# A change to a kernel

A Trainium2 kernel in raw Bass. Each change is traced through the code before it is run; then its result is given, and at the end why.

## The inputs

From the reference program:

~~~python
D_MODEL = 1024
BATCH = 1
SEQ = 512
DEPTH = 1
MIX_WIDTH = D_MODEL
DA_HEADS = 4
DA_QK_DIM = 64
DA_V_DIM = 2 * DA_QK_DIM
DA_WIDTH = DA_HEADS * DA_V_DIM
RET_HEADS = 4
RET_QK_DIM = 64
RET_V_DIM = 2 * RET_QK_DIM
RET_WIDTH = RET_HEADS * RET_V_DIM
Q_BLOCK = 128
RET_CHUNK = 128
EPS = 1e-6
DA_Q_COLS = DA_HEADS * 2 * DA_QK_DIM
DA_K_COLS = DA_HEADS * 2 * DA_QK_DIM
DA_V_COLS = DA_WIDTH
DA_G_COLS = DA_WIDTH
RET_Q_COLS = RET_HEADS * RET_QK_DIM
RET_K_COLS = RET_HEADS * RET_QK_DIM
RET_V_COLS = RET_WIDTH
RET_G_COLS = RET_WIDTH
IN_WIDTH = DA_Q_COLS + DA_K_COLS + DA_V_COLS + DA_G_COLS + RET_Q_COLS + RET_K_COLS + RET_V_COLS + RET_G_COLS
CONV_WIDTH = D_MODEL
CONV_K = 3
N_Q_HEADS = 16
N_KV_HEADS = 4
HEAD_DIM = 64
ATTN_WIDTH = N_Q_HEADS * HEAD_DIM
KV_WIDTH = N_KV_HEADS * HEAD_DIM
WINDOW = 128
BLOCK = 128
N_BRANCHES = 2
NEG_INF = -1e30
IN_COLS = sum(IN_SIZES)
SPLIT_POINTS = tuple(int(c) for c in np.cumsum(IN_SIZES)[:-1])
_drawn_inputs = setup_inputs
def setup_inputs(seed=0):
    out = dict(first_inputs(seed))
    for name, value in second_inputs(seed + 1).items():
        if name != "x":
            out[name + "_2"] = value
    return out
def setup_inputs(seed=0):
    import zlib
    import numpy as np
    out = dict(_drawn_inputs(seed))
    spreads = {}
    factors = {'norm_w': 3.102,
     'q_norm_w': 8.0,
     'k_norm_w': 8.0,
     'lambda_q1': 64.0,
     'lambda_q2': 3.71,
     'lambda_k2': 5.695,
     'subln_w': 8.0,
     'q_norm_g_2': 39.417,
     'k_norm_g_2': 33.595,
     'sinks_2': 64.0,
     'gate_b_2': 64.0,
     'norm_g_2': 3.589}
    for name, (base, spread) in spreads.items():
        noise = np.random.default_rng([zlib.crc32(name.encode()), seed]).standard_normal(out[name].shape)
        drawn = base * np.exp(spread * noise) if base else spread * noise
        out[name] = __import__('jax').numpy.asarray(drawn.astype(out[name].dtype))
    for name, factor in factors.items():
        out[name] = (out[name] * factor).astype(out[name].dtype)
    return out
~~~

## The kernel

This version passes the check below. Parts that the changes do not touch are left out, as marked.

~~~python
from contextlib import ExitStack
import concourse.bass as bass
from concourse import mybir
F32 = mybir.dt.float32
F32R = mybir.dt.float32r
I32 = mybir.dt.int32
ALU = mybir.AluOpType
ACT = mybir.ActivationFunctionType
AXX = mybir.AxisListType.X
P = 128
S = 512
ST = S // P
D = 1024
KC = D // P
EPS = 1e-6
# ... lines 16 to 18 left out
DA_HEADS = 4
# ... lines 20 to 92 left out
            (NAT, [("w_out", 0)]), (NAT, [("w_out", 512)]),
            (NAT, [("w_in_2", K2)]), (NAT, [("w_in_2", Q2)]), (NAT, [("w_in_2", Q2 + 512)]),
            (TRA, [("w_in_2", Z2 + P * j) for j in range(4)]),
            (TRA, [("w_in_2", Z2 + 512 + P * j) for j in range(4)])][u]
    if u < U_COUT:
        t = u - U_CONV
        return TRA, [("w_in_2", c + P * t) for c in (CV, CC, CB, CZ)]
    return TRA, [("w_conv_out_2", P * (4 * (u - U_COUT) + j)) for j in range(4)]
UNIT = [unit_columns(u) for u in range(UNITS)]
NATURAL_BEFORE = [sum(UNIT[v][0] == NAT for v in range(u)) for u in range(UNITS)]
# ... lines 103 to 109 stand in the diff
SO_SUM_AT = (AOUT - 4, AOUT - 3, AOUT - 3, AOUT - 2)
SO_HI_AT = ((AOUT - 1, 0), (AOUT - 1, 1), (AOUT, 0), (AOUT, 1))
SO_LOW_AT = ((AOUT, 0), (AOUT, 1), (AOUT + 1, 1), (AOUT + 2, 1))
XS_HOOKS = (7, 7, 8, 9)
XD_HOOKS = (10, 11, 12, 13, 14, 15, 16, 18)
TURNS = [("KT", U_Q, 0, 3), ("QT", U_V, 0, 4), ("KT2", U_Q20, 0, 3), ("QT2", U_Q21, 0, 3), ("QT2", U_Z0, 4, 4)]
def steps_after(n, half):
    out = []
    i = 2 * n + half
    if i == 0:
        out.append(("XT", 2))
# ... lines 121 to 141 left out
    for kind, unit, first, later in TURNS:
        j = 2 * (n - 4 * unit) + half - later
        if 0 <= j < 4:
            out.append((kind, first + j))
    i = 2 * (n - 4 * U_KV) + half
    out += [("XS", s) for s in range(ST) if XS_HOOKS[s] == i]
    if i in XD_HOOKS:
        out.append(("XD", XD_HOOKS.index(i)))
    if (n, half) == (4 * U_RQK + 1, 0):
        out.append(("DECAYS", 0))
# ... lines 152 to 157 stand in the diff
        out.append(("TW", g - 2))
    if 0 <= g < DA_STEPS:
        out.append(("S", g))
    if 1 <= g < DA_STEPS + 1:
        out.append(("W", g - 1))
    if 3 <= g < DA_STEPS + 3 and g % ST == (ST - 1 + 3) % ST:
        out.append(("AN", (g - 3) // ST))
# ... lines 165 to 173 stand in the diff
            out += [("KV", h), ("RS", h)]
        if 1 <= h < RET_HEADS + 1:
            out.append(("RA", h - 1))
    finals = {21: 0, 22: 1, 23: 2, 25: 3, 27: 4, 29: 5, 32: 6, 34: 7}
    if g in finals:
        out.append(("F", finals[g]))
    if g - 1 in finals:
        out.append(("FL", finals[g - 1]))
    if g in RET_NORMS:
        out.append(("RB", RET_NORMS.index(g)))
# ... lines 184 to 219 left out
def build(nc, a):
    with ExitStack() as ctx:
        def sb(name, shape, dt=F32, stack=ctx):
            return stack.enter_context(nc.sbuf_tensor(name, shape, dt))
        def sem(name):
            return ctx.enter_context(nc.semaphore(name))
# ... lines 226 to 250 left out
        rs_v = sb("rs_v", [P, 32]); rs_y = sb("rs_y", [P, 32]); rs_t = sb("rs_t", [P, 32])
# ... lines 252 to 263 left out
        one = ExitStack()
        scoring = ExitStack()
        q_stack = sb("q_stack", [P, 2 * DA_HEADS, S], F32R, stack=scoring)
        scoring.close()
        rk_own = sb("rk_own", [P, RET_HEADS, S], stack=one)
        q_decT = sb("q_decT", [P, RET_HEADS, S], stack=one)
# ... lines 270 to 272 left out
        va = sb("va", [P, ST, 512], stack=one)
        rqk = sb("rqk", [P, ST, 512], stack=one)
        prob = sb("prob", [P, 2, 2, S], stack=one)
# ... lines 276 to 278 left out
        rqT = sb("rqT", [P, 2, S], stack=one)
        sq = sb("sq", [P, S], stack=one)
        th = sb("th", [P, S], stack=one)
        rs_row_1 = sb("rs_row_1", [P, S], stack=one)
        o_raw = sb("o_raw", [P, 4, ST, P], stack=one)
        vr = sb("vr", [P, ST, 512], stack=one)
        gT = sb("gT", [P, KC, S], stack=one)
        mix_hi = sb("mix_hi", [P, KC, S], F32R, stack=one)
        mix_lo = sb("mix_lo", [P, KC, S], F32R, stack=one)
        k_hi2, k_lo2 = mix_hi, mix_lo
        table = sb("table", [P, 2, TAB], stack=one)
        diff = sb("diff", [P, TAB], stack=one)
        k_decay = sb("k_decay", [P, ST, RET_HEADS, 2, HD], stack=one)
        dmat = sb("dmat", [P, RET_HEADS, P], stack=one)
        decays = sb("decays", [P, 2, RET_HEADS, P], stack=one)
        lam_s = sb("lam_s", [P, 2], stack=one); lam_e = sb("lam_e", [P, 2], stack=one); neg_lam = sb("neg_lam", [P, 1], stack=one)
        first_use = sb("first_use", [P, 1], stack=one)
        lam_j = sb("lam_j", [P, HD], stack=one)
# ... lines 297 to 302 stand in the diff
        rec = sb("rec", [P, 8, 2], stack=one); lam_rec = sb("lam_rec", [P, 2, 1], stack=one)
        one.close()
        stage = prob[:].rearrange("p a b s -> p (a b) s")
        two = ExitStack()
        x1 = sb("x1", [P, ST, D], stack=two)
        gating = ExitStack()
        gT2 = sb("gT2", [P, KC, S], stack=gating)
        gating.close()
        part = sb("part", [P, KC, S], stack=two)
        convolved = ExitStack()
# ... lines 313 to 434 left out
        def halves(c):
            return (slice(0, HD), slice(HD, P))[::1 - 2 * c]
# ... lines 437 to 442 left out
        score = ctx.enter_context(nc.psum_tensor("score", [P, 2, S], F32))
# ... lines 444 to 469 left out
        dec_abs = sem("dec_abs"); dec_exp = sem("dec_exp")
        lam_sum = sem("lam_sum"); lam_exp = sem("lam_exp")
        weights_ready = sem("weights_ready")
        sq_done = sem("sq_done"); sq_used = sem("sq_used")
        heads_done = sem("heads_done")
        qk_hi_done = sem("qk_hi_done")
        qk2_hi_done = sem("qk2_hi_done")
        t_done = sem("t_done"); t_free = sem("t_free")
        scores_done = sem("scores_done"); score_read = sem("score_read")
        neg_max = sem("neg_max"); exp_done = sem("exp_done"); weight_done = sem("weight_done")
# ... lines 480 to 486 stand in the diff
        th_done = sem("th_done"); mix_hi_done = sem("mix_hi_done"); mixed = sem("mixed")
        scores2 = sem("scores2"); score2_copied = sem("score2_copied"); score2_read = sem("score2_read"); neg_max2 = sem("neg_max2")
        exp2_done = sem("exp2_done"); weight2_done = sem("weight2_done")
        rec2_done = sem("rec2_done")
        v2_hi_done = sem("v2_hi_done"); pT_done = sem("pT_done"); pT_hi_done = sem("pT_hi_done"); pT_split = sem("pT_split")
        av2_done = sem("av2_done")
        o2_low = sem("o2_low")
        o2_summed = sem("o2_summed")
        o2_gated = sem("o2_gated")
        o2_split = sem("o2_split"); yc_done = sem("yc_done"); merged = sem("merged")
        cv_zero = sem("cv_zero")
        act_chain = sem("act_chain"); dve_chain = sem("dve_chain"); pool_chain = sem("pool_chain")
# ... lines 499 to 537 left out
        def _(sp):
# ... lines 539 to 559 left out
            for i in range(1, 4):
                cols_i = slice(256 * i, 256 * i + 256)
# ... lines 562 to 579 left out
            def load_x_again(i):
                if i == 0:
                    sp.wait_ge(av_done, DA_STEPS + RET_HEADS)
                h, pair = divmod(i, 2)
                tiles, columns = slice(2 * pair, 2 * pair + 2), slice(512 * h, 512 * h + 512)
                sp.dma_start(x1[:, tiles, columns],
                             a["x"][0, 256 * pair:256 * pair + 256, columns].rearrange("(t p) d -> p t d", p=P)).then_inc(x_again[h], 16)
# ... lines 587 to 604 left out
                    sp.dma_start(a["out"][0, t * P:(t + 1) * P, col * 512:(col + 1) * 512],
                                 x1[:, t, col * 512:(col + 1) * 512]).then_inc(out_written, 16)
            sp.wait_ge(out_written, 16 * 2 * ST)
        @block.gpsimd
        def _(pool):
            pool.memset(ident[:], 0.0).then_inc(pool_chain, 1)
            pool.wait_ge(pool_chain, 1)
            pool.affine_select(out=ident[:], in_=ident[:], compare_op=ALU.not_equal, fill=1.0, base=0,
                               pattern=[[-1, P]], channel_multiplier=1).then_inc(setup, 1)
            pool.iota(table[:, 0, :].bitcast(I32), pattern=[[1, TAB]], base=-CENTRE, channel_multiplier=-1).then_inc(setup, 1)
# ... lines 615 to 624 stand in the diff
                raw, hi, _ = ring(n)
# ... lines 626 to 631 stand in the diff
                    blocks = blocks[:1]
                pool.wait_ge(pT_hi_done, m + 1)
                if m:
                    pool.wait_ge(av2_done, m)
                for c, (op, base, pattern, step) in enumerate(blocks):
                    pool.affine_select(out=pT_hi[:, c, :, :], in_=pT[:, 0, :, :], compare_op=op, fill=0.0,
                                       base=base, pattern=pattern, channel_multiplier=step)
                pool.wait_ge(pT_done, m + 1)
                for c, (op, base, pattern, step) in enumerate(blocks):
                    last = pool.affine_select(out=pT_lo[:, c, :, :], in_=pT[:, 1, :, :], compare_op=op, fill=0.0,
# ... lines 642 to 673 left out
            pool.wait_ge(raw_landed[0], 16)
            pool.tensor_scalar(w_hi[:, 0, 512:D], w_raw[:, 0, 512:D], 1.0, 1.0, ALU.mult, ALU.mult).then_inc(hi_done, 1)
            for n in range(1, SLOTS - 1):
                round_piece(n)
            for n in range(GATES):
                for half in range(2):
                    if half == 1:
                        for m in ROUNDED_AT.get(n, ()):
                            if not AOUT <= m < COUT:
                                round_piece(m)
# ... lines 684 to 689 stand in the diff
                    if SO_SUM_AT[i] == n:
                        attended_sum(i)
                if n in SUM_AT:
                    gather(SUM_AT.index(n))
            for m in ROUNDED_AT[GATES]:
                round_piece(m)
            for n in LOW_BY_DMA:
                gather_low(n)
        @block.scalar
        def _(act):
# ... lines 700 to 702 left out
            def done(ins):
                chain[0] += 1
                ins.then_inc(act_chain, 1)
                act.wait_ge(act_chain, chain[0])
            def take_xt(m):
# ... lines 708 to 711 left out
                act.activation(x_raw[b][0][:, c, :], xt_banks[c % 4], ACT.Copy, scale=norm_cols[:, m:m + 1]).then_inc(xt_hi_done, 1)
# ... lines 713 to 718 left out
            act.activation(first_use[:], ident[:, 0:1], ACT.Copy)
# ... lines 720 to 728 left out
            def distance_table(h):
                act.activation(table[:, h % 2, :], diff[:], ACT.Abs, scale=2.0 ** (-8.0 * (h + 1) / DA_HEADS)).then_inc(distance_done, 1)
            def round_out(n):
                raw, hi, _ = ring(n)
                act.wait_ge(raw_landed[slot_of(n)], 16 * landings(n))
                wait_room(act, n)
                act.activation(hi, raw, ACT.Copy).then_inc(out_hi_done, 1)
            def round_block(n):
                raw, hi, _ = ring(n)
                act.wait_ge(raw_landed[slot_of(n)], 16 * landings(n))
                wait_room(act, n)
                act.activation(hi, raw, ACT.Copy).then_inc(block_hi_done, 1)
                if n in LOW_BY_DMA:
                    act.wait_ge(block_hi_done, n - ROUNDED_BY_ACT + 1)
                    act.activation(ring(n)[2], hi.bitcast(F32), ACT.Copy, scale=-1.0).then_inc(minus_done, 1)
            def take_first(c):
# ... lines 745 to 748 left out
                act.activation(u_sum, gate_banks[7 * c % 8], ACT.Copy).then_inc(u_copied, 1)
            def take_first_out(pair):
# ... lines 751 to 754 left out
                act.activation(u_sum, out_bank(7 * pair), ACT.Copy).then_inc(out_first, 1)
            def take_tanh(c, r):
                act.wait_ge(combined, 7 * c + COMBINED[(S4, A22)[r]])
                for h in range(2):
                    for g in range(2):
                        t = KC * g + c + 4 * h
                        x = logit[:, r, h, g, :]
                        last = act.activation(x, x, ACT.Tanh, bias=half_b[:, t:t + 1], scale=0.5 - h)
                last.then_inc(logits_done, 1)
            def round_merged(c, r):
                act.wait_ge(gated, 6 * c + 3 * r + 3)
                act.activation(pair_of(m_hi, c, r)[:, r:2, :], pair_of(part, c, r)[:, r:2, :], ACT.Copy).then_inc(m_hi_done, 1)
            def gate_step(x):
# ... lines 768 to 784 left out
                if PRODUCTS + 1 <= x < PRODUCTS + 3:
                    for k in (2 * (x - PRODUCTS - 1), 2 * (x - PRODUCTS - 1) + 1):
                        act.wait_ge(s_summed, k + 1)
                        for t in (k, k + 4):
                            act.activation(s_hi[:, t, :], part[:, t, :], ACT.Copy).then_inc(s_hi_done, 1)
            last_tanh = ()
            def take_low(m):
# ... lines 792 to 794 left out
                for odd in range(2):
                    act.activation(o2_sum[odd * HD:(odd + 1) * HD, :, :], o2_heads(slice(HD, P), odd), ACT.Copy).then_inc(o2_low, 1)
            def take_retention(m):
                act.wait_ge(rt_done, m + 1)
                if m == 0:
                    act.wait_ge(halves_set, 4)
                if m == 2:
                    act.wait_ge(av_done, DA_STEPS)
                if m < 2:
                    for c in range(2):
                        last = act.activation(rk_own[:, 2 * m + c, :], score[:, m % 2, :], ACT.Copy, scale=half_of[:, c:c + 1])
                else:
                    last = act.activation(rqT[:, m - 2, :], score[:, m % 2, :], ACT.Copy)
                last.then_inc(rt_free, 1)
            for n in range(PIECES):
                for half in range(2):
                    for kind, m in STEPS[(n, half)]:
                        if kind == "RT":
                            take_retention(m)
                    for u, j in tiles_done(n, half):
# ... lines 815 to 818 left out
                        if u in (U_K, U_Q):
# ... lines 820 to 824 left out
                            act.activation(stage[:, j, :], b, ACT.Copy, scale=rs_x[:, 0, j:j + 1]).then_inc(evacuated[j], 1)
                        elif u == U_V:
                            act.wait_ge(t_done, T_USE[("KT", 3)] + 1)
                            act.activation(va[:, j, :], b, ACT.Copy, scale=rs_x[:, 0, j:j + 1]).then_inc(evacuated[j], 1)
                        elif u == U_RQK:
                            act.wait_ge(t_done, T_USE[("KT", 3)] + 1)
                            act.activation(rqk[:, j, 0:256], b[:, 0:256], ACT.Copy, scale=rs_x[:, 0, j:j + 1])
                            act.activation(rqk[:, j, 256:512], b[:, 256:512], ACT.Copy, scale=rs_k[:, j:j + 1]).then_inc(evacuated[j], 1)
                        elif u == U_RV:
                            act.activation(vr[:, j, :], b, ACT.Copy, scale=rs_x[:, 0, j:j + 1]).then_inc(evacuated[j], 1)
                        elif u in (U_GA, U_GR):
# ... lines 836 to 839 left out
                            act.activation(th[:], gT[:, g, :], ACT.Tanh, scale=0.5).then_inc(th_done, 1)
                        elif u in (U_O0, U_O1):
# ... lines 842 to 845 left out
                            act.activation(sq[:], x1[:, j, h * 512:(h + 1) * 512], ACT.Square,
                                           accum_out=ssq_half[:, j, h:h + 1]).then_inc(ssq_done, 1)
                        elif u == U_KV:
                            act.wait_ge(rs_done, 2)
                            done(act.activation(stage2[:, j, 0:256], b[:, 0:256], ACT.Copy, scale=rs_x[:, 1, j:j + 1]))
                            act.activation(v2[:, j, :, 0, :],
                                                b[:, 256:512].rearrange("p (h d) -> p h d", h=KV_HEADS),
                                                ACT.Copy, scale=rs_x[:, 1, j:j + 1]).then_inc(v2_hi_done, 1)
                            square(sq2[:, 0:256], stage2[:, j, 0:256])
                        elif u in (U_Q20, U_Q21):
# ... lines 856 to 858 left out
                            act.activation(held[:, j, :], b, ACT.Copy, scale=rs_x[:, 1, j:j + 1]).then_inc(evacuated[j], 1)
                            wait_evacuated(act, u, j)
                            square(sq2[:], held[:, j, :])
                        elif U_CONV <= u < U_COUT and j == 0:
                            if u > U_CONV:
                                wait_evacuated(act, u - 1, 1)
                            act.activation(vt[:], b, ACT.Copy).then_inc(evacuated[0], 1)
                        else:
                            if u >= U_COUT:
                                t = 4 * (u - U_COUT) + j
                                act.wait_ge(out_combined, OUT_PIECES)
                                act.activation(part[:, t, :], b, ACT.Copy, scale=0.5).then_inc(evacuated[j], 1)
# ... lines 871 to 876 left out
                            act.activation(th2[:], b, ACT.Tanh, scale=0.5).then_inc(th_done, 1)
                    if n == FINAL + 2 * A11 + 1:
                        wait_block(act, A11, half)
                        act.wait_ge(combined, 7 * PAIRS)
                        act.activation((th2, acc)[half][:], block_banks[0][half], ACT.Copy).then_inc(p1_copied, 1)
                    if n >= GATES and half == 1:
                        gate_step(n - GATES)
                    if (n, half) in SO_HI_AT:
                        product, after_sums = ((S2, 3), (S1, 1), (S4, 4), (S3, 2))[SO_HI_AT.index((n, half))]
                        act.wait_ge(so_summed, after_sums)
                        act.activation(sum_of_attended(product)[0], raw_sum(product), ACT.Copy).then_inc(so_hi_done, 1)
# ... lines 888 to 892 left out
                    if half == 1 and COUT + 2 <= n < COUT + 6:
                        q = n - COUT - 2
                        act.wait_ge(sx_summed, (4, 6, 8, 10)[q])
                        act.activation(quarter(sx_hi, *SX_AT[q]), quarter(sx, *SX_AT[q]), ACT.Copy).then_inc(sx_hi_done, 1)
                    if (n, half) in ((4 * U_K + 3, 1), (4 * U_Q + 3, 1)):
                        for j in range(ST):
                            wait_evacuated(act, n // 4, j)
                            square((sq, th)[j % 2][:], stage[:, j, :], 2)
                    for kind, m in STEPS[(n, half)]:
# ... lines 902 to 906 left out
                        elif kind == "RS_ROW":
                            act.wait_ge(rs_turned, m + 1)
                            act.activation(rs_row_1[:], bank_o[:], ACT.Copy).then_inc(rs_row_done, 1)
                        elif kind == "XS":
                            act.wait_ge(rs_done, 2)
                            act.activation(xs[:, :, m * P:(m + 1) * P], x1[:, m, :].rearrange("p (k d) -> p k d", k=KC),
                                           ACT.Copy, scale=rs_x[:, 1, m:m + 1]).then_inc(xs_done, 1)
                        elif kind == "XD":
                            act.wait_ge(xd_done, m + 1)
                            act.activation(xt_hi[:, m, :], xd_banks[m % 3], ACT.Copy, scale=norm_cols[:, KC + m:KC + m + 1]).then_inc(xd_hi_done, 1)
                        elif kind == "PARAMS":
                            act.wait_ge(dec_abs, 1)
                            act.activation(dec_e[:], dec_a[:], ACT.Exp, scale=-1.0).then_inc(dec_exp, 1)
                            act.wait_ge(lam_sum, 1)
                            act.activation(lam_e[:], lam_s[:], ACT.Exp).then_inc(lam_exp, 1)
                        elif kind == "KT":
# ... lines 923 to 925 left out
                            for mp in range(2):
                                here, there = halves(mp)
                                for r in (here, there):
                                    last = act.activation(k_hi2[r, 2 * m + mp, :], turn_banks[m % 2][here, :], ACT.Copy, scale=kw[here, :])
                                last.then_inc(qk_hi_done, 1)
                        elif kind == "QT":
                            act.wait_ge(t_done, T_USE[(kind, m)] + 1)
                            for mp in range(2):
                                here, _ = halves(mp)
                                act.activation(q_stack[here, 2 * m + mp, :], bank_t[here, :], ACT.Copy, scale=qws[here, :]).then_inc(qk_hi_done, 1)
                        elif kind == "TW":
# ... lines 937 to 939 left out
                            act.activation(wT[:, m % 2, :], bank_t[:], ACT.Copy).then_inc(t_free, 1)
                        elif kind == "S":
# ... lines 942 to 946 left out
                            if m % ST == 0 and ST <= m < DA_STEPS - ST:
                                distance_table(m // ST + 1)
                        elif kind == "RA" or kind == "AV" and m % ST == ST - 1:
                            h = m // ST if kind == "AV" else DA_HEADS + m
                            act.wait_ge(av_done, m + 1 if kind == "AV" else DA_STEPS + m + 1)
                            if h >= 4:
                                act.wait_ge(t_done, T_USE[("F", h - 4)] + 1)
                            o = o_raw[:, h % 4, :, :].rearrange("p i v -> p (i v)")
                            if kind == "AV":
                                for i in range(ST):
                                    last = act.activation(o_raw[:, h, i, :], bank_o[:, i * P:(i + 1) * P], ACT.Copy,
                                                          scale=rec[:, (m - m % ST + i) % 8, 0:1])
                                last.then_inc(o_free, 1)
                            else:
# ... lines 961 to 966 stand in the diff
                        elif kind == "KT2":
                            act.wait_ge(t_done, T_USE[(kind, m)] + 1)
                            act.activation(k2_hi[:, m, :], bank_t[:], ACT.Copy, scale=k2w).then_inc(qk2_hi_done, 1)
                        elif kind == "QT2":
                            act.wait_ge(t_done, T_USE[(kind, m)] + 1)
                            for c in range(2):
                                here, _ = halves(c)
                                act.activation(q2(2 * m + c)[here, :, :], bank_t[here, :].rearrange("p (s q) -> p s q", s=ST),
                                               ACT.Copy, scale=q2ws[here, :]).then_inc(qk2_hi_done, 1)
                        elif kind == "S2":
                            if m >= KV_HEADS:
                                act.wait_ge(scores2, m + 1)
                                act.wait_ge(t_done, T_USE[("TP", m - 2)] + 1)
                                act.activation(own_scores(prob2[:, m % 2, :, 0:P]), two_keys(1), ACT.Copy).then_inc(score2_copied, 1)
# ... lines 981 to 987 left out
                        elif kind == "W2":
                            act.wait_ge(rec2_done, m + 1)
                            for r in range(GROUP):
                                last = act.activation(prob2[:, m % 2, r, 0:P], prob2[:, m % 2, r, 0:P], ACT.Copy, scale=rec2[:, m % 4, r:r + 1])
# ... lines 992 to 994 left out
                        elif kind == "OS":
                            act.wait_ge(o2_gated, WIN_STEPS)
                            tokens = slice(0, 256 if m < 4 else S)
                            act.activation(o2_hi[:, m, tokens], gT2[:, m, tokens], ACT.Copy).then_inc(o2_hi_done, 1)
                        elif kind == "TP":
# ... lines 1000 to 1002 left out
                            act.activation(pT[:, 0, :, :], bank_t[:].rearrange("p (r x) -> p r x", r=GROUP), ACT.Copy).then_inc(pT_hi_done, 1)
# ... lines 1004 to 1009 left out
                        act.wait_ge(decay_arg, 1)
                        act.activation(ret_c[:], ret_c[:], ACT.Exp).then_inc(decay_done, 1)
                    if (n, half) == (4 * U_RQK + 2 + RET_HEADS, 0):
                        act.wait_ge(decay_arg, 1 + RET_HEADS)
                        act.activation(dmat[:], dmat[:], ACT.Exp).then_inc(decay_done, 1)
                        act.activation(decays[:], decays[:], ACT.Exp).then_inc(decay_done, 1)
        @block.vector
        def _(dve):
            chain = [0]
            def done(ins):
# ... lines 1020 to 1034 stand in the diff
                dve.scalar_tensor_tensor(out=x_raw[b][1][:, c, :], in0=xt_banks[c % 4], scalar=norm_cols[:, m:m + 1],
                                         in1=x_raw[b][0][:, c, :].bitcast(F32), op0=ALU.mult, op1=ALU.subtract).then_inc(xt_split, 1)
            def split_piece(n):
                if AOUT <= n < COUT:
                    dve.wait_ge(out_hi_done, n - AOUT + 1)
                elif n < ROUNDED_BY_ACT:
                    dve.wait_ge(hi_done, n + 1 - (OUT_PIECES if n >= COUT else 0))
                else:
                    dve.wait_ge(block_hi_done, n - ROUNDED_BY_ACT + 1)
                raw, hi, lo = ring(n)
                dve.tensor_tensor(lo, raw, hi.bitcast(F32), ALU.subtract).then_inc(w_split, 1)
            dve.memset(sq[:], 0.0).then_inc(warm_ready, 1)
# ... lines 1047 to 1089 left out
            def prepare_decays():
                dve.wait_ge(diff_done, 1)
                minus_p = diff[:, CENTRE:CENTRE + 1]
                for c in range(2):
                    here, there = halves(c)
                    dve.memset(half_of[here, c:c + 1], 1.0).then_inc(halves_set, 1)
                    dve.memset(half_of[there, c:c + 1], 0.0).then_inc(halves_set, 1)
# ... lines 1097 to 1114 left out
            def head_sums(dst, buf, heads):
                sums[0] += 1
                dve.wait_ge(sq_done, sums[0])
                dve.tensor_reduce(dst, buf.rearrange("p (h d) -> p h d", h=heads), AXX, ALU.add).then_inc(sq_used, 1)
# ... lines 1119 to 1122 left out
            def take_tiles(n, half):
                for u, j in tiles_done(n, half):
                    b = bank(u, j)
                    if u in (U_K, U_Q, U_KV, U_Q20, U_Q21):
                        heads = 4 if u == U_KV else 8
                        st, buf = (stage, sq) if u < U_KV else (stage3 if u == U_Q21 else stage2, sq2)
# ... lines 1129 to 1133 left out
                        for i in {0: (), 1: (), 2: (0, 1, 2), 3: (3,)}[j] if u in (U_K, U_Q) else (j,):
                            src = th if u in (U_K, U_Q) and i % 2 else buf
                            head_sums(rs_v[:, heads * i:heads * i + heads], src[:, 0:heads * HD], heads)
                        if j == 3:
                            dve.wait_ge(sq_used, sums[0])
                            rsqrt(4 * heads, HD)
                            for s in range(ST):
                                y = rs_y[:, heads * s:heads * s + heads]
                                src = st[:, s, 0:heads * HD].rearrange("p (h d) -> p h d", h=heads)
                                if u == U_K:
                                    dve.tensor_tensor(k_heads[:, s, :].rearrange("p (h d) -> p h d", h=heads), src,
                                                      y.unsqueeze(2).broadcast_to([P, heads, HD]), ALU.mult).then_inc(heads_done, 1)
                                elif u == U_KV:
                                    dst = k_dup[:, s, :]
                                    dve.tensor_tensor(
                                        dst.rearrange("p (h c d) -> p h c d", h=heads, c=2),
                                        src.unsqueeze(2).broadcast_to([P, heads, 2, HD]),
                                        y.unsqueeze(2).unsqueeze(3).broadcast_to([P, heads, 2, HD]), ALU.mult).then_inc(heads_done, 1)
                                else:
                                    dve.tensor_tensor(src, src, y.unsqueeze(2).broadcast_to([P, heads, HD]),
# ... lines 1154 to 1229 left out
            def input_sums(q):
                x = [[[quarter(t, row, col).bitcast(F32) for t in (xt_hi, xt_lo)] for col in range(2)] for row in range(2)]
                s1, s2, s4, s3 = (quarter(sx, *at) for at in SX_AT)
                def add(out, one, other, op):
                    dve.tensor_tensor(out, one, other, op).then_inc(sx_summed, 1)
                    sx_count[0] += 1
                    dve.wait_ge(sx_summed, sx_count[0])
                def minus(out, one, other):
                    dve.scalar_tensor_tensor(out=out, in0=one, scalar=-1.0, in1=other, op0=ALU.mult, op1=ALU.subtract).then_inc(sx_summed, 1)
# ... lines 1239 to 1300 left out
            def gate_step(x):
                c, i = divmod(x, 7)
                ended = c - 1 if 0 < c <= PAIRS else None
                if i == 0 and ended is not None:
# ... lines 1305 to 1307 left out
                if i == 1 and ended is not None:
                    merged_low(ended, 1)
                if i == 2 and ended is not None:
# ... lines 1311 to 1332 left out
            def add_blocks(product, s):
# ... lines 1334 to 1339 left out
                def add(i, out, one, other, op=ALU.add):
                    if added(product, s, i) > 1:
                        dve.wait_ge(x_added, added(product, s, i) - 1)
                    dve.tensor_tensor(out, one, other, op).then_inc(x_added, 1)
# ... lines 1344 to 1363 left out
            def take_steps(n, half):
                for kind, m in STEPS[(n, half)]:
                    if kind == "XT":
                        take_xt_low(m)
                    elif kind == "RS_X":
                        dve.wait_ge(ssq_done, ST + 2 * ST * m)
                        if m == 0:
                            done(dve.tensor_copy(rs_v[:, 0:ST], ssq[:]))
                        else:
                            done(dve.tensor_tensor(rs_v[:, 0:ST], ssq_half[:, :, 0], ssq_half[:, :, 1], ALU.add))
                        rsqrt(ST, D)
                        if m == 0:
                            dve.tensor_scalar(rs_k[:], rs_y[:, 0:ST], QK_SCALE, None, ALU.mult)
                        dve.tensor_copy(rs_x[:, m, :], rs_y[:, 0:ST]).then_inc(rs_done, 1)
                        if m == 0:
                            dve.memset(ones, 1.0)
                            dve.tensor_tensor(diag.rearrange("p (s r) -> p s r", s=ST), ident[:].unsqueeze(1).broadcast_to([P, ST, P]),
                                              rs_y[:, 0:ST].unsqueeze(2).broadcast_to([P, ST, P]), ALU.mult).then_inc(diag_done, 1)
# ... lines 1382 to 1392 left out
                    elif kind in ("KT", "QT"):
                        for mp in range(2):
                            here, there = halves(mp)
                            dve.wait_ge(qk_hi_done, 2 * T_USE[(kind, m)] + mp + 1)
                            dst, high, scale = (k_lo2, k_hi2, kw) if kind == "KT" else (q_stack, q_stack, qws)
                            b = turn_banks[m % 2 if kind == "KT" else 0]
                            for r in ((here, there) if kind == "KT" else (there,)):
                                low = dve.scalar_tensor_tensor(out=dst[r, 2 * m + mp, :], in0=b[here, :], scalar=scale[here, :],
# ... lines 1401 to 1443 left out
                        dve.scalar_tensor_tensor(out=prob[:, sl, 0, :], in0=prob[:, sl, 1, :], scalar=lam_rec[:, sl, 0:1],
                                                 in1=prob[:, sl, 0, :], op0=ALU.mult, op1=ALU.add).then_inc(weight_done, 1)
                    elif kind == "RN":
                        dve.wait_ge(decay_done, 1)
                        if m == 0:
                            for j in range(ST):
                                wait_evacuated(dve, U_RQK, j)
                        dve.tensor_tensor(k_decay[:, :, :, m, :], rqk[:, :, 256:512].rearrange("p s (h d) -> p s h d", h=RET_HEADS),
                                          ret_c[:, m, :].unsqueeze(1).unsqueeze(3).broadcast_to([P, ST, RET_HEADS, HD]),
                                          ALU.mult).then_inc(ret_scaled, 1)
                    elif kind == "RT" and m >= 2:
                        if m == 2:
                            dve.wait_ge(decay_done, 3)
                        dve.wait_ge(rt_done, m + 1)
                        for c in range(2):
                            here, h = slice(c * HD, (c + 1) * HD), 2 * (m - 2) + c
                            for d in range(2):
                                last = dve.tensor_tensor(q_decT[d * HD:(d + 1) * HD, h, :].rearrange("p (s q) -> p s q", s=ST),
                                                         score[here, m % 2, :].rearrange("p (s q) -> p s q", s=ST),
                                                         decays[here, d, h, :].unsqueeze(1).broadcast_to([HD, ST, P]), ALU.mult)
                        last.then_inc(q_decayed, 1)
                    elif kind == "KV":
                        kv, state = ([t[:, c * P:(c + 1) * P] for c in range(ST)] for t in (score[:, 0, :], prob[:, m % 2, 1, :]))
                        f, b = slice(0, HD), slice(HD, P)
                        dve.wait_ge(kr_done, 2 * m + 1)
                        if m < 2:
                            dve.wait_ge(weight_done, DA_STEPS)
                        else:
                            dve.wait_ge(av_done, DA_STEPS + m - 1)
# ... lines 1473 to 1484 left out
                    elif kind == "RS":
                        dve.wait_ge(kr_done, 2 * m + 2)
                        if m == 0:
                            dve.wait_ge(decay_done, 2)
                        if m < 2:
                            dve.wait_ge(t_done, T_USE[("TW", DA_STEPS - 1)] + 1)
                        dve.tensor_tensor(prob[:, m % 2, 0, :].rearrange("p (c q) -> p c q", c=ST), score[:, 1, :].rearrange("p (c q) -> p c q", c=ST),
                                          dmat[:, m, :].unsqueeze(1).broadcast_to([P, ST, P]), ALU.mult).then_inc(kr_free, 1)
                    elif kind == "AN":
                        h = m
# ... lines 1495 to 1512 stand in the diff
                        dve.scalar_tensor_tensor(out=gT[:, m, :], in0=bank_t[:], scalar=sub_s[:, 0:1] if m < DA_HEADS else 0.5,
                                                 in1=gT[:, m, :], op0=ALU.mult, op1=ALU.mult).then_inc(t_free, 1)
                    elif kind == "FL":
                        dve.wait_ge(mix_hi_done, m + 1)
                        dve.tensor_tensor(mix_lo[:, m, :], gT[:, m, :], mix_hi[:, m, :].bitcast(F32), ALU.subtract).then_inc(mixed, 1)
                    elif kind == "S2":
                        i, j = divmod(m, KV_HEADS)
                        if m == 0:
                            dve.wait_ge(setup_mask, 1)
                        dve.wait_ge(scores2, m + 1)
# ... lines 1523 to 1531 left out
                        else:
                            dve.wait_ge(score2_copied, m - KV_HEADS + 1)
                            for b in range(2):
                                last = dve.copy_predicated(prob2[:, m % 2, b::2, 0:P],
                                                           mask[:, P:2 * P].bitcast(I32).unsqueeze(1).broadcast_to([P, 2, P]),
# ... lines 1537 to 1554 left out
                    elif kind == "AG":
# ... lines 1556 to 1558 left out
                        for odd in range(2):
                            r = slice(odd * HD, (odd + 1) * HD)
                            dve.wait_ge(o2_low, 2 * m + odd + 1)
                            dve.tensor_tensor(o2_sum[r, :, :], o2_heads(slice(0, HD), odd), o2_sum[r, :, :], ALU.add).then_inc(o2_summed, 1)
# ... lines 1563 to 1565 left out
                    elif kind == "OS":
                        dve.wait_ge(o2_gated, WIN_STEPS)
                        dve.wait_ge(o2_hi_done, m + 1)
                        tokens = slice(0, 256 if m < 4 else S)
# ... lines 1570 to 1615 left out
        def _(pe):
# ... lines 1617 to 1638 left out
            def step(kind, m):
# ... lines 1640 to 1703 left out
                elif kind == "RT":
                    if m < 2:
                        pe.wait_ge(score_read, 2 * DA_STEPS)
                    else:
                        pe.wait_ge(rt_free, m - 1)
                    if m == 0:
                        for j in range(ST):
                            wait_evacuated(pe, U_RQK, j)
                    for s in range(ST):
                        if m < 2:
                            src = rqk[:, s, 256 + m * P:256 + (m + 1) * P]
                        else:
                            src = rqk[:, s, (m - 2) * P:(m - 1) * P]
                        last = pe.transpose(score[:, m % 2, s * P:(s + 1) * P], src, ident[:])
                    last.then_inc(rt_done, 1)
# ... lines 1719 to 1725 stand in the diff
                    else:
                        pe.wait_ge(kr_free, 2 * m - 1)
                    for c in range(ST):
                        last = pe.matmul(score[:, 0, c * P:(c + 1) * P], k_decay[:, c, m, :, :].rearrange("p c d -> p (c d)"),
                                         vr[:, c, m * P:(m + 1) * P], start=True, stop=True)
                    last.then_inc(kr_done, 1)
# ... lines 1732 to 1737 stand in the diff
                    last.then_inc(kr_done, 1)
                elif kind == "RA":
                    pe.wait_ge(kr_free, 2 * m + 2)
                    pe.wait_ge(o_free, DA_HEADS + m)
                    for c in range(ST):
                        tile = slice(c * P, (c + 1) * P)
                        pe.matmul(bank_o[:, tile], prob[:, m % 2, 0, tile], vr[:, c, m * P:(m + 1) * P], start=True, stop=False)
                        last = pe.matmul(bank_o[:, tile], q_decT[:, m, tile], prob[:, m % 2, 1, tile], start=False, stop=True)
                    last.then_inc(av_done, 1)
                elif kind == "F":
                    pe.wait_ge(o_normed, m + 1)
                    transposes((kind, m), [o_raw[:, m % 4, i, :] for i in range(ST)], quarters(bank_t))
# ... lines 1750 to 1756 left out
                elif kind == "S2":
                    i, j = divmod(m, KV_HEADS)
                    keys = slice(max(i - 1, 0) * P, (i + 1) * P)
                    width = P if i == 0 else 2 * P
# ... lines 1761 to 1764 left out
                    for r in range(GROUP):
                        dst = score[:, r % 2, (r // 2) * 256:(r // 2) * 256 + width]
# ... lines 1767 to 1772 left out
                elif kind == "AV2":
                    i, j = divmod(m, KV_HEADS)
                    pe.wait_ge(pT_split, m + 1)
                    if m == 0:
                        for s in range(ST):
                            wait_evacuated(pe, U_KV, s)
                        pe.wait_ge(o_free, DA_HEADS + RET_HEADS)
# ... lines 1780 to 1787 left out
            def keep_busy(count):
                for _ in range(count):
                    pe.matmul(bank(U_K, 3)[:, 0:256], sq[:, 0:P], sq[:, 0:256], start=True, stop=True)
# ... lines 1791 to 1966 left out
~~~

## The check

Each version is built for the chip and then run in the instruction-level simulator with its race detector on. The run must end, and the outputs must be finite and agree with the reference within bounds. A version can fail by a data race, a semaphore race, a deadlock, NaN or inf, wrong values, a read of memory that it has not written, or a refusal by the build. The simulator fills memory that was never written with NaN and refuses most reads of bytes that still belong to an earlier tile.

## Change 1, to the kernel above

~~~diff
--- before.py
+++ after.py
@@ -103,7 +103,7 @@
 DA_STEPS = DA_HEADS * ST
 WIN_STEPS = ST * KV_HEADS
 DA_FIRST = 4 * U_RQK
-RET_FIRST = DA_STEPS + 4
+RET_FIRST = DA_STEPS + 5
 RET_NORMS = (RET_FIRST + 3, RET_FIRST + 5, RET_FIRST + 9, RET_FIRST + 11)
 WIN_FIRST = 4 * U_Z0 + 5
 X_AGAIN_AT = range(4 * U_O0 + 3, 4 * U_O0 + 7)
@@ -152,6 +152,9 @@
     if half == 0 and 4 * U_RQK + 2 <= n < 4 * U_RQK + 2 + RET_HEADS:
         out.append(("DMAT", n - 4 * U_RQK - 2))
     g = 2 * (n - DA_FIRST) + half
+    x = 2 * (g - DA_STEPS - 1)
+    if 0 <= x < 4:
+        out += [("RT", x), ("RT", x + 1)]
     if 3 <= g < DA_STEPS + 3:
         out.append(("AV", g - 3))
     if 2 <= g < DA_STEPS + 2:
@@ -165,9 +168,6 @@
     out += [("ON", h) for h in range(DA_HEADS) if g == DA_STEPS + 3 + h // 2]
     if g in (10, 11):
         out.append(("RN", g - 10))
-    x = 2 * (g - DA_STEPS - 1)
-    if 0 <= x < 4:
-        out += [("RT", x), ("RT", x + 1)]
     h, odd = divmod(g - RET_FIRST, 2)
     if not odd:
         if 0 <= h < RET_HEADS:
@@ -297,6 +297,7 @@
         dec = sb("dec", [P, 8], stack=one); dec_a = sb("dec_a", [P, 8], stack=one); dec_e = sb("dec_e", [P, 8], stack=one)
         dec_z = sb("dec_z", [P, 8], stack=one); dec_q = sb("dec_q", [P, 8], stack=one); dec_p = sb("dec_p", [P, 8], stack=one)
         log_g = sb("log_g", [P, 8], stack=one); steps_to = sb("steps_to", [P, 2], stack=one); half_of = sb("half_of", [P, 2], stack=one)
+        rs_o = sb("rs_o", [P, 2 * DA_STEPS], stack=one); ret_mean = sb("ret_mean", [P, DA_STEPS], stack=one); minus_half = sb("minus_half", [P, ST], stack=one)
         ret_c = sb("ret_c", [P, 4, RET_HEADS], stack=one); rs_k = sb("rs_k", [P, ST], stack=one)
         neg_log_b = sb("neg_log_b", [P, 4], stack=one)
         mx = sb("mx", [P, 2, 2], stack=one); neg_mx = sb("neg_mx", [P, 2, 2], stack=one); den = sb("den", [P, 2, 2], stack=one)
@@ -480,7 +481,7 @@
         av_done = sem("av_done"); o_free = sem("o_free"); o_normed = sem("o_normed")
         diff_done = sem("diff_done"); distance_done = sem("distance_done")
         decay_arg = sem("decay_arg"); decay_done = sem("decay_done")
-        ret_scaled = sem("ret_scaled"); q_decayed = sem("q_decayed"); halves_set = sem("halves_set")
+        ret_scaled = sem("ret_scaled"); q_decayed = sem("q_decayed"); o_root = sem("o_root"); o_mean = sem("o_mean"); halves_set = sem("halves_set")
         rt_done = sem("rt_done"); rt_free = sem("rt_free")
         kr_done = sem("kr_done"); kr_free = sem("kr_free")
         gates_done = sem("gates_done")
@@ -615,10 +616,10 @@
             def prepare_mask():
                 pool.wait_ge(piece_done, 4 * U_KV)
                 pool.memset(mask[:], 0.0).then_inc(pool_chain, 1)
-                pool.wait_ge(pool_chain, 2)
+                pool.wait_ge(pool_chain, 3)
                 pool.affine_select(out=mask[:], in_=mask[:], compare_op=ALU.is_ge, fill=BIG, base=P,
                                    pattern=[[-1, 2 * P]], channel_multiplier=1).then_inc(pool_chain, 1)
-                pool.wait_ge(pool_chain, 3)
+                pool.wait_ge(pool_chain, 4)
                 pool.affine_select(out=mask[:], in_=mask[:], compare_op=ALU.is_ge, fill=BIG, base=-1,
                                    pattern=[[1, 2 * P]], channel_multiplier=-1).then_inc(setup_mask, 1)
             def round_piece(n):
@@ -626,6 +627,13 @@
                 pool.wait_ge(raw_landed[slot_of(n)], 16 * landings(n))
                 wait_room(pool, n)
                 pool.tensor_scalar(hi, raw, 1.0, 1.0, ALU.mult, ALU.mult).then_inc(hi_done, 1)
+            def retention_root(m):
+                columns = slice(ST * m, ST * m + ST)
+                if m == 0:
+                    pool.memset(minus_half[:], -0.5).then_inc(pool_chain, 1)
+                    pool.wait_ge(pool_chain, 2)
+                pool.wait_ge(o_mean, m + 1)
+                pool.tensor_tensor(rs_o[:, DA_STEPS + ST * m:DA_STEPS + ST * m + ST], ret_mean[:, columns], minus_half[:], ALU.pow).then_inc(o_root, 1)
             def part_keys(m):
                 blocks = [(ALU.is_ge, 0, [[0, GROUP], [1, P]], -1), (ALU.is_ge, -1, [[0, GROUP], [-1, P]], 1)]
                 if m < KV_HEADS:
@@ -684,6 +692,8 @@
                     for kind, m in STEPS[(n, half)]:
                         if kind == "TP":
                             part_keys(m)
+                        elif kind == "RB":
+                            retention_root(m)
                 if n == 4 * U_Q20:
                     prepare_mask()
                 for i in range(4):
@@ -961,6 +971,13 @@
                                 act.activation(o, bank_o[:], ACT.Copy).then_inc(o_free, 1)
                             act.wait_ge(o_free, h + 1)
                             square(sq[:], o)
+                        elif kind in ("ON", "RB"):
+                            h = m if kind == "ON" else DA_HEADS + m
+                            act.wait_ge(o_root, 1 if kind == "ON" else m + 2)
+                            for i in range(ST):
+                                o = o_raw[:, h % 4, i, :]
+                                last = act.activation(o, o, ACT.Copy, scale=rs_o[:, ST * h + i:ST * h + i + 1])
+                            last.then_inc(o_normed, 1)
                         elif kind == "F":
                             act.wait_ge(t_free, T_USE[(kind, m)] + 1)
                             act.activation(mix_hi[:, m, :], gT[:, m, :], ACT.Copy).then_inc(mix_hi_done, 1)
@@ -1020,15 +1037,18 @@
                 chain[0] += 1
                 ins.then_inc(dve_chain, 1)
                 dve.wait_ge(dve_chain, chain[0])
-            def rsqrt(n, width):
+            def rsqrt(n, width, out=None, ready=None):
                 v, y, t = rs_v[:, 0:n], rs_y[:, 0:n], rs_t[:, 0:n]
                 done(dve.tensor_scalar(v, v, 1.0 / width, EPS, ALU.mult, ALU.add))
                 done(dve.tensor_scalar(t.bitcast(I32), v.bitcast(I32), 1, None, ALU.logical_shift_right))
                 done(dve.tensor_scalar(y.bitcast(I32), t.bitcast(I32), -1.0, float(RSQRT_SEED), ALU.mult, ALU.add))
-                for _ in range(3):
+                for i in range(3):
                     done(dve.scalar_tensor_tensor(out=t, in0=y, scalar=-0.5, in1=y, op0=ALU.mult, op1=ALU.mult))
                     done(dve.tensor_tensor(t, t, v, ALU.mult))
-                    done(dve.scalar_tensor_tensor(out=y, in0=t, scalar=1.5, in1=y, op0=ALU.add, op1=ALU.mult))
+                    if i == 2 and ready is not None:
+                        dve.scalar_tensor_tensor(out=out, in0=t, scalar=1.5, in1=y, op0=ALU.add, op1=ALU.mult).then_inc(ready, 1)
+                    else:
+                        done(dve.scalar_tensor_tensor(out=y, in0=t, scalar=1.5, in1=y, op0=ALU.add, op1=ALU.mult))
             def take_xt_low(m):
                 b, c = divmod(m, KC)
                 dve.wait_ge(xt_hi_done, m + 1)
@@ -1495,18 +1515,12 @@
                         head_sums(rs_v[:, ST * h:ST * h + ST], sq[:], ST)
                         if h == DA_HEADS - 1:
                             dve.wait_ge(sq_used, sums[0])
-                            rsqrt(DA_STEPS, P)
-                    elif kind == "ON":
-                        o = o_raw[:, m, :, :]
-                        dve.tensor_tensor(o, o, rs_y[:, ST * m:ST * m + ST].unsqueeze(2).broadcast_to([P, ST, P]), ALU.mult).then_inc(o_normed, 1)
+                            rsqrt(DA_STEPS, P, rs_o[:, 0:DA_STEPS], o_root)
                     elif kind == "RB":
-                        h = m
-                        head_sums(rs_v[:, 0:ST], sq[:], ST)
+                        mean = ret_mean[:, ST * m:ST * m + ST]
+                        head_sums(mean, sq[:], ST)
                         dve.wait_ge(sq_used, sums[0])
-                        dve.wait_ge(o_normed, DA_HEADS + h)
-                        rsqrt(ST, P)
-                        o = o_raw[:, h, :, :]
-                        dve.tensor_tensor(o, o, rs_y[:, 0:ST].unsqueeze(2).broadcast_to([P, ST, P]), ALU.mult).then_inc(o_normed, 1)
+                        dve.tensor_scalar(mean, mean, 1.0 / P, EPS, ALU.mult, ALU.add).then_inc(o_mean, 1)
                     elif kind == "F":
                         dve.wait_ge(t_done, T_USE[(kind, m)] + 1)
                         dve.wait_ge(gates_done, m + 1)
@@ -1719,7 +1733,7 @@
                 elif kind == "KV":
                     if m == 0:
                         pe.wait_ge(rt_free, 4)
-                        pe.wait_ge(q_decayed, 2)
+                        pe.wait_ge(q_decayed, 1)
                         pe.wait_ge(ret_scaled, 2)
                         for j in range(ST):
                             wait_evacuated(pe, U_RV, j)
@@ -1732,6 +1746,8 @@
                 elif kind == "RS":
                     if m:
                         pe.wait_ge(kr_free, 2 * m)
+                    else:
+                        pe.wait_ge(q_decayed, 2)
                     for c in range(ST):
                         last = pe.matmul(score[:, 1, c * P:(c + 1) * P], rk_own[:, m, c * P:(c + 1) * P],
                                          rqT[:, m // 2, c * P:(c + 1) * P], start=True, stop=True)
~~~

### Trace

1. Hunks in order.
- `RET_FIRST` 20 to 21. `RET_NORMS` becomes (24, 26, 30, 32), from (23, 25, 29, 31). `finals` is untouched.
- The "RT" pairs move ahead of "AV" in the step list; still at g = 17 and 18.
- New SBUF `rs_o` [P,32], `ret_mean` [P,16], `minus_half` [P,4].
- New semaphores `o_root`, `o_mean`.
- `prepare_mask` waits on `pool_chain` become 3 and 4.
- New `retention_root` on GpSimd, called for "RB".
- "ON" and "RB" scaling goes to ScalarE, incrementing `o_normed`.
- `rsqrt` gains `out` and `ready`; AN 3 writes `rs_o[:, 0:16]`.
- VectorE "ON" is removed; VectorE "RB" writes `ret_mean` and increments `o_mean`.
- PE: KV 0 waits `q_decayed` 1, RS 0 waits 2.

2. `pool_chain`: ident memset gives 1; `minus_half` memset gives 2, awaited as 2; mask memset gives 3, awaited; the first select gives 4, awaited. This needs RB 0 before `n == 4 * U_Q20`. RB 0 stands at g = 24, n = 4·U_RQK + 12, three units after U_RQK. `unit_columns` lists two w_out units, then K2, then Q2, and the gate units come after RQK and RV, so Q20 is later. The count closes.

3. New operands. `rs_o` is 32 fp32 = 128 bytes per partition, `ret_mean` 64, `minus_half` 16: small. GpSimd reads and writes only SBUF here, so the PSUM prohibition does not apply. Whether GpSimd takes ALU.pow in a tensor_tensor the Trainium skill does not say; it stays a small residual. The values are right: mean·(1/P) + EPS, to the power −0.5.
 `rs_o` columns: AN 3 writes 0 to 15, the pool writes 16+4m to 19+4m. ScalarE reads `ST * h + i` with h = 4+m, that is 16+4m+i. Written before read, given `o_root`.

4. Could `o_root` be met by the wrong increment? ON waits 1; VectorE increments once at AN 3, the pool once per RB. The pool's first needs `o_mean` 1, which needs the square from ScalarE's RA 0 (g = 23), after ScalarE's ON waits (g = 19, 20) in its program order. So the wait for 1 is met only by AN 3. RB m waits m+2 = 1 + (m+1). Ordered.

5. RT moved before AV. At g = 18 ScalarE's `take_retention(2)` waits `av_done` ≥ 16, from AV 15, also at g = 18. PE now issues RT 2 and RT 3 first; they need `rt_free` 1 and 2, which ScalarE gave for m = 0, 1 at g = 17. Then PE reaches AV 15. TW 15 is at g = 17 on ScalarE, before its g = 18 wait. No cycle there on the printed lines.

6. KV 0 writes score bank 0. Its earlier readers are RT 2 (`m % 2` = 0): VectorE's `q_decayed` 1 and ScalarE's `rt_free` 4 cover them. RS 0 writes bank 1, read by RT 3: `q_decayed` 2. Closed. RA 0 reads all of `q_decT` after `kr_free` 2, which follows RS 0, hence after both. Closed.

7. Removed VectorE waits: RB no longer waits `o_normed` DA_HEADS + h, which protected `rs_y` use; `rs_v` and `rs_y` are no longer used by RB. `mean` is summed with `sq_used`, waited, then scaled in place and published by `o_mean`. Closed.

8. The shift of the retention schedule. With RET_FIRST = 21, RA m stands at g = 21 + 2(m+1): 23, 25, 27, 29. RB: 24, 26, 30, 32. F stays at 21, 22, 23, 25, 27, 29, 32, 34 and FL one later each: FL 5 at g = 30.
 PE dependencies of F: F 4 (27) needs RB 0 (24); F 5 (29) needs RB 1 (26); F 6 (32) needs RB 2 (30); F 7 (34) needs RB 3 (32). In order. RA m waits `t_done` for F m: RA 3 at 29, F 3 at 25. In order.

9. Does the single `sq` buffer tie RA 3 to RB 2? ScalarE's RA ends with `square(sq[:], o)`; VectorE's RB reads the same buffer by `head_sums(mean, sq[:], ST)` and increments `sq_used`.
 RA 3's square at g = 29 overwrites what RB 2 must read at g = 30. The body of `square` is left out. Between RA 2's square and RA 3's square, though, a wait must hold ScalarE until RB 2 has summed; with RA 3 at 28 and RB 2 at 29 in the version before, the same overwrite would otherwise be a race on `sq`, and that version passes. The printed RA lines just before the square wait only on ScalarE's own `o_free`. `sq_used` is the semaphore incremented by the sum, so the wait is in `square` or near it.
 So in the new version ScalarE stops within RA 3, at g = 29, until VectorE runs RB 2 at g = 30.

10. What does VectorE need from ScalarE before RB 2? The list for one g is built in this order: KV, RS, RA, then `("F", finals[g])`, then `("FL", finals[g - 1])`, then RB.
 At g = 29: RA 3, then F 5. At g = 30: FL 5, then RB 2.
 VectorE at g = 30 meets FL 5 before RB 2: `dve.wait_ge(mix_hi_done, m + 1)`, that is 6. The sixth increment comes from ScalarE's F 5: `act.activation(mix_hi[:, m, :], gT[:, m, :], ACT.Copy).then_inc(mix_hi_done, 1)`. ScalarE walks the same STEPS list, so F 5 comes after RA 3 at g = 29.
 Cycle: ScalarE RA 3 square waits for VectorE RB 2's `sq_used`; VectorE RB 2 stands behind FL 5; FL 5 waits for ScalarE F 5; F 5 stands behind RA 3.

11. The same places with RET_FIRST = 20: RA 3 at g = 28, FL 4 at g = 28 (needs F 4 at 27, before RA 3), VectorE's F 5 at 29, then RB 2 at 29, and FL 5 at 30 after RB 2. No cycle, consistent with the passing version. The half-step shift against the unmoved `finals` makes the cycle.
 Earlier pairs: RB 0 at 24 before RA 1 at 25; RB 1 at 26 before RA 2 at 27. They do not meet it. The left-out lines 184 to 219 might sort STEPS, but no printed line does so.

12. Weighing: the semaphore counts, banks and new reads close. The cycle in step 10 does not depend on timing, only on program order in two queues and the reuse of `sq`. Forecast: the run stops with ScalarE in RA 3 and VectorE in FL 5, a deadlock. The remaining doubt is the left-out `square` body and any reordering of STEPS.

Verdict before the run: it deadlocks (chance of passing: 9 in 100).

### Result

The version failed with a data race.

~~~text
PsumBankConflict: PSUM bank conflict (core 0): Activation READ(score) and the earlier DVE READ(score) both use PSUM bank 4, partitions 0-31, and nothing orders them: the earlier instruction is DVE instruction #310 and engine Activation is only synchronized with DVE instructions through #307.
Prior Instruction I-2753 : DVE TensorTensor out=[dt.float32@q_decT_set+131072:[[2048, 64], [1, 512]]] in=[dt.float32@score_set:[[1024, 64], [1, 512]], dt.float32@decays_set+512:[[1024, 64], [0, 4], [1, 128]]] op=AluOpType.mult 
Current Instruction I-1231 : ACT Activation wait:S[av_done]>=16 out=[dt.float32@rqT_set:[[1024, 128], [1, 512]]] in=[dt.float32@score_set:[[1024, 128], [1, 512]], 0, 1, 0] func=ActivationFunctionType.Copy  update:S[rt_free]++1
~~~

## Trying a fix

The message sets ScalarE's copy of `score` into `rqT` (waiting `av_done` >= 16: `take_retention(2)`) against VectorE's `tensor_tensor` of RT 2 into `q_decT`, instruction #310; ScalarE is synchronized with VectorE only through #307. Both read bank 0 of `score` after `rt_done` 3. At g = 18 VectorE used to run AN 3 first: its `sq_done` wait needs the square of ScalarE's AV 15, which follows both retention copies there. Moving the RT block ahead of AV also moved it ahead of AN, so that order is gone, for RT 3 as well. VectorE must wait for each copy's `rt_free`; this keeps the early transposes on TensorE.

Steps 9 to 11 show a second slip that this one likely hid. RB 2 has to precede FL 5, so its offset in `RET_NORMS` becomes 8, g = 29.

~~~diff
--- before.py
+++ after.py
@@ -105,5 +105,5 @@
 DA_FIRST = 4 * U_RQK
 RET_FIRST = DA_STEPS + 5
-RET_NORMS = (RET_FIRST + 3, RET_FIRST + 5, RET_FIRST + 9, RET_FIRST + 11)
+RET_NORMS = (RET_FIRST + 3, RET_FIRST + 5, RET_FIRST + 8, RET_FIRST + 11)
 WIN_FIRST = 4 * U_Z0 + 5
 X_AGAIN_AT = range(4 * U_O0 + 3, 4 * U_O0 + 7)
@@ -1476,4 +1476,5 @@
                             dve.wait_ge(decay_done, 3)
                         dve.wait_ge(rt_done, m + 1)
+                        dve.wait_ge(rt_free, m + 1)
                         for c in range(2):
                             here, h = slice(c * HD, (c + 1) * HD), 2 * (m - 2) + c
~~~

`rt_free` 3 and 4 come from ScalarE's RT 2 and RT 3, so each VectorE read follows the copy. ScalarE waits here only for `rt_done` and for AV 15, whose weights were made before g = 18, so no cycle forms. At g = 29 VectorE meets F 5 and then RB 2, releasing RA 3 before FL 5. The risks are GpSimd reaching RB 2 behind its rounding, the left-out body of `square`, and faults later than the first stop; passing is somewhat more likely than not. Chance of passing: 64 in 100.

The patched version passed the check.

The run confirms that the patched version passes in the simulator; it was not run on a chip. The `rt_free` wait cures the race. It rules out only the overlap of each VectorE read with ScalarE's copy from the same bank, which the chip does not allow, and it leaves `dve.wait_ge(rt_done, m + 1)` implied. The `RET_NORMS` hunk was not tested alone, so the pass does not prove the cycle, which rests on a guess at the left-out `square`. Another place for a fix of that cycle is the list order of RB and FL, which was not tried.

## Why change 1 failed

The rule is the Trainium skill's, on its PSUM page: a ScalarE read at the same time as a VectorE read on one bank and quadrant raises `PSUM_COLLISION` and mostly returns wrong data. Before the change, the AN step that stood ahead of RT on VectorE kept the two reads apart, through a square that ScalarE runs after its early loop of retention copies. That the square increments `sq_done` is inferred from the wait in `head_sums`, because the body of `square` is left out. On hardware the fault would appear when the two reads overlap in time; that was not run.

The trace in hindsight. Step 5 examined the moved RT only for a cycle, "No cycle there on the printed lines", and never asked which waits had separated the bank's two readers. Step 6 made both readers safe against the later writes of KV and RS, and did not ask whether two reads of one bank need an order between them. The printed list order would have shown the loss. Step 6 also says that RA 0 reads all of `q_decT`; it reads only `q_decT[:, 0, tile]`, which does not change its conclusion.

Step 12 then wrote that "the semaphore counts, banks and new reads close", which is false for the two readers of the `score` banks, and so it ranked g = 29 first although g = 18 comes earlier.

The deadlock of step 10 was not reached by the failing run and stays unconfirmed; it rests on a wait in `square` that step 9 inferred. The patched version does not have that cycle: its `RET_NORMS` is (24, 26, 29, 32), so on VectorE RB 2 at g = 29 comes before FL 5 at g = 30.

To carry over. When a step is moved within a list that several engines walk, find for each PSUM bank and quadrant it touches which waits of the steps it jumped over kept the accesses of any two engines apart, ScalarE reads against VectorE reads included.
